# A change to a kernel

A Trainium2 kernel in raw Bass. Each change is traced through the code before it is run; then its result is given, and at the end why.

## The inputs

From the reference program:

~~~python
D_MODEL = 1024
BATCH = 1
SEQ = 128
DEPTH = 4
DEC_BATCH = 1
DEC_SEQ = 512
PAST_LEN = 128
GRID_W = 64
N_MIXERS = 3
N_GQA_LAYERS = (DEPTH + 2) // 3
N_DIFF_LAYERS = (DEPTH + 1) // 3
N_MLSTM_LAYERS = DEPTH // 3
HEAD_DIM = 64
Q_BLOCK = 128
ROPE_THETA = 10000.0
NORM_EPS = 1e-6
GQA_HEADS = 16
GQA_KV_HEADS = 4
GQA_GROUP = GQA_HEADS // GQA_KV_HEADS
GQA_Q_W = GQA_HEADS * HEAD_DIM
GQA_KV_W = GQA_KV_HEADS * HEAD_DIM
GQA_BRANCH = GQA_Q_W
GQA_IN = GQA_Q_W + 2 * GQA_KV_W + GQA_BRANCH
DIFF_HEADS = 8
DIFF_QK_W = DIFF_HEADS * 2 * HEAD_DIM
DIFF_V_DIM = 2 * HEAD_DIM
DIFF_BRANCH = DIFF_HEADS * DIFF_V_DIM
DIFF_IN = 2 * DIFF_QK_W + 2 * DIFF_BRANCH
MLSTM_INNER = 2 * D_MODEL
MLSTM_HEADS = 4
MLSTM_HEAD_DIM = MLSTM_INNER // MLSTM_HEADS
MLSTM_QKV_BLOCK = 4
MLSTM_N_BLOCKS = MLSTM_INNER // MLSTM_QKV_BLOCK
MLSTM_CONV_K = 4
MLSTM_CHUNK = 64
MLSTM_IN = 2 * MLSTM_INNER
kernel_name = "hybrid_diffusion_gqa_diff_mlstm_step"
~~~

The reference program's inputs, by name, type and shape:

~~~text
x_prompt: float32 [1, 128, 1024]
x_sample: float32 [1, 512, 1024]
cache_gqa_k: float32 [1, 2, 128, 4, 64]
cache_gqa_v: float32 [1, 2, 128, 4, 64]
cache_diff_k: float32 [1, 1, 128, 8, 2, 64]
cache_diff_v: float32 [1, 1, 128, 8, 128]
state_mlstm_C: float32 [1, 1, 2, 4, 512, 512]
state_mlstm_n: float32 [1, 1, 2, 4, 512]
state_mlstm_m: float32 [1, 1, 2, 4]
c: float32 [1, 1024]
c_ctx: float32 [1024]
norm_g: float32 [4, 1024]
w_mod: float32 [4, 1024, 3072]
b_mod: float32 [4, 3072]
gqa_w_in: float32 [2, 1024, 2560]
gqa_q_norm_g: float32 [2, 64]
gqa_k_norm_g: float32 [2, 64]
gqa_w_out: float32 [2, 1024, 1024]
diff_w_in: float32 [1, 1024, 4096]
diff_lambda_q1: float32 [1, 64]
diff_lambda_k1: float32 [1, 64]
diff_lambda_q2: float32 [1, 64]
diff_lambda_k2: float32 [1, 64]
diff_subln_g: float32 [1, 128]
diff_w_out: float32 [1, 1024, 1024]
mlstm_w_in: float32 [1, 1024, 4096]
mlstm_conv_w: float32 [1, 4, 2048]
mlstm_conv_b: float32 [1, 2048]
mlstm_w_q: float32 [1, 512, 4, 4]
mlstm_w_k: float32 [1, 512, 4, 4]
mlstm_w_v: float32 [1, 512, 4, 4]
mlstm_w_gate_f: float32 [1, 6144, 8]
mlstm_b_gate_f: float32 [1, 8]
mlstm_w_gate_b: float32 [1, 6144, 8]
mlstm_b_gate_b: float32 [1, 8]
mlstm_mh_norm_g: float32 [1, 2048]
mlstm_skip: float32 [1, 2048]
mlstm_w_out: float32 [1, 2048, 1024]
final_norm_g: float32 [1024]
~~~

## The kernel

This version passes the check below. Parts that the changes do not touch are left out, as marked.

~~~python
import math
from contextlib import ExitStack
import numpy as np
import concourse.bass as bass
from concourse import mybir
F32 = mybir.dt.float32
F32R = mybir.dt.float32r
ALU = mybir.AluOpType
ACT = mybir.ActivationFunctionType
AX = mybir.AxisListType
P = 128
D = 1024
KT = D // P
NP_, NS = 128, 512
T = NP_ + NS
PAST = 128
HD = 64
DEPTH = 4
EPS = 1e-6
SM = HD ** -0.5
AO = 192
TO = 128
QT = T // P
GQ_KV = 4
GQ_Q = 16
MI = 2048
MH = 4
MD = MI // MH
MB = MD // P
RAW, SPL = 3, 3
NEG = -1e30
class Seen:
    def __init__(self):
        self.count, self.per, self.marks, self.i = {}, {}, {}, None
# ... lines 35 to 37 left out
    def __call__(self, sem, by=1):
        self.count[sem.name] = self.count.get(sem.name, 0) + by
        return sem, self.value(sem.name, self.count[sem.name])
    def lend(self, buffer, sem, by=1):
        self.count[sem.name] = self.count.get(sem.name, 0) + by
        self.marks[buffer] = (sem, self.count[sem.name])
    def back(self, eng, buffer):
        if buffer in self.marks:
            sem, count = self.marks[buffer]
            eng.wait_ge(sem, self.value(sem.name, count))
# ... lines 48 to 71 left out
def build(nc, A, O, scratch, stop=4):
    kinds = ["gqa", "diff", "mlstm", "gqa"][:stop]
    with ExitStack() as ctx:
        def sb(name, shape, dt=F32, c=None):
            return (c or ctx).enter_context(nc.sbuf_tensor(name, shape, dt))
        def sem(name):
            return ctx.enter_context(nc.semaphore(name))
# ... lines 79 to 86 left out
        cols = sb("cols", [P, 3, P])
        cond = sb("cond", [P, 2 * KT])
        mod = sb("mod", [P, 24, 2])
        amul = sb("amul", [P, KT, 2])
# ... lines 91 to 97 stand in the diff
        FING, QG, KG, SUBG, LAM = 16, 24, 26, 28, 29
        CONVB, CONVW, MHG, SKIP = 0, 16, 80, 96
        att = ExitStack()
        yh = sb("yh", [P, KT, T], F32R, att)
        yl = sb("yl", [P, KT, T], F32R, att)
        z = sb("z", [P, 2, T], F32, att)
        kv = sb("kv", [P, T + PAST], F32, att)
        qn = sb("qn", [P, 2, T], F32, att)
        kst = sb("kst", [P, 2, 2, T + PAST], F32R, att)
        qst = sb("qst", [P, 4, T], F32R, att)
        vtm = sb("vtm", [P, QT + 1, P], F32, att)
        ck = sb("ck", [P, P], F32, att)
# ... lines 110 to 116 stand in the diff
        att.close()
        AW = 11 * P
        ml = ExitStack()
# ... lines 120 to 137 left out
        idle3 = sb("idle3", [P, 1], F32, ml)
# ... lines 139 to 164 left out
        back = ExitStack()
# ... lines 166 to 168 left out
        acc = [ctx.enter_context(nc.psum_tensor(f"acc{b}", [P, 1024], F32)) for b in range(2)]
        pt = ctx.enter_context(nc.psum_tensor("pt", [P, 1024], F32))
        ob = [ctx.enter_context(nc.psum_tensor(f"ob{b}", [P, 512], F32)) for b in range(2)]
# ... lines 172 to 174 left out
        proj_done = [sem(f"proj_done{s}") for s in range(SPL)]
        acc_full = [sem(f"acc_full{b}") for b in range(2)]
        acc_free = [sem(f"acc_free{b}") for b in range(2)]
        ob_full = [sem(f"ob_full{b}") for b in range(2)]
        ob_free = [sem(f"ob_free{b}") for b in range(2)]
# ... lines 180 to 205 left out
        NLAM, SUBS = 5, 6
# ... lines 207 to 211 left out
        MODS = {None: ((8, 8, 8), 2), "gqa": ((8, 8, 8), 1), "diff": ((0, 0, 24), 2), "mlstm": ((12, 12, 0), 1)}
        MO = 256
        steps = [(qt, j) for qt in range(QT) for j in range(2)]
        NST = len(steps)
# ... lines 216 to 297 left out
        def mlstm_pe(pe, seen, turn, buffer, project, mod_panel, pool_takes):
# ... lines 299 to 347 left out
            for n in range(6):
                src = crow[:, n * P:(n + 1) * P] if n < 5 else wirow[:, 0:P]
# ... lines 350 to 356 left out
            def head_b(h):
                pool_takes(1, 1)
                pe.wait_ge(*seen(bd_ready))
                for d in range(2):
                    for buf in (("pt",), ("ob0", "ob1"))[d]:
                        seen.back(pe, buf)
                    dst = (lambda o, w: pt[:, o:o + w]) if d == 0 else (lambda o, w: ob[o // 512][:, 0:w])
# ... lines 364 to 459 left out
            for r in range(2):
                pe.wait_ge(*seen(y_ready, KT))
                def outs(i, r=r):
                    for s in range(2):
                        project(s, *((hh, hl) if r == 0 else (yh, yl)), freed_by=x_ready)
                seen.repeat(pe, KT // 2, outs)
            for s in range(2):
                seen(raw_full[s], 32 * KT)
# ... lines 468 to 474 stand in the diff
                def silu(blk):
                    act.wait_ge(*seen(cv_ready))
                    act.activation(xc[:, blk, 0:P], cv[:, blk % 2, 0:P], ACT.Silu, bias=hcol[:, blk:blk + 1])
                    act.activation(xc[:, blk, P:T], cv[:, blk % 2, P + 2:T + 2], ACT.Silu, bias=hcol[:, blk:blk + 1]).then_inc(xc_done, 1)
                for blk in range(MB):
                    b, _ = use(False)
                    act.wait_ge(*seen(proj_done[blk % 2]))
                    act.copy(xm_at(blk, 0, P), acc[b][:, AO:AO + P])
                    act.copy(xm_at(blk, P, T), acc[b][:, AO + P:AO + T]).then_inc(xm_copied, 1)
# ... lines 484 to 493 left out
                act.dma_start(scratch["xm"][bass.ds(h, 1)].rearrange("a b p t -> p (a b) t"), xm[:, :, :]).then_inc(spill, 16)
                act.dma_start(scratch["xc"][bass.ds(h, 1)].rearrange("a b p t -> p (a b) t"), xc[:, :, :]).then_inc(spill, 16)
# ... lines 496 to 509 left out
            act.activation(r1[:, :], r1[:, :], ACT.Exp, scale=-1.0).then_inc(mact_step, 1)
            act.wait_ge(*seen(mact_step))
            act.activation(r1[:, :], r1[:, :], ACT.Ln, bias=ones[0:64, 0:1]).then_inc(ln_ready, 1)
# ... lines 513 to 515 left out
            act.activation(wirow[:, 0:P], crow[:, 0:P], ACT.Exp, bias=nml[:, 0:1]).then_inc(rows_ready, 1)
            use()
            def head_b(h):
                for u in range(3):
                    b, full = use()
                    act.wait_ge(*full)
                    if u < 2:
                        act.copy(mv[:, 2 * u:2 * u + 2, :], acc[b][:, :].rearrange("p (a c) -> p a c", a=2)).then_inc(qkv_copied, 1)
                    else:
                        act.copy(mv[:, 4, :], acc[b][:, 0:512])
                        act.copy(ktm[:, :], acc[b][:, 512:1024]).then_inc(qkv_copied, 1)
                for n in range(2):
                    for blk in range(MB):
# ... lines 529 to 532 left out
                        act.copy((mq, mk)[n][:, blk, :], acc[b][:, AO:AO + T]).then_inc(qkv_copied, 1)
                act.wait_ge(*seen(mdiag_ready, 2))
                for i in range(QT):
                    use()
                    for d in range(2):
                        c0, c1, _ = tri(d, i)
# ... lines 539 to 541 left out
                        bias = ccol[:, d, i:i + 1]
                        ins = act.activation(two[:, d, t0:t0 + P], mdg[:, d, t0:t0 + P], ACT.Exp, scale=-1.0, bias=bias)
                        o0, o1 = (t0 + P, c1) if d == 0 else (c0, t0)
                        if i and o1 > o0:
                            src = pt[:, o0 - P:o1 - P] if d == 0 else ob[0][:, o0 - P:o1 - P]
                            ins = act.activation(two[:, d, o0:o1], src, ACT.Exp, scale=-1.0, bias=bias)
                        ins.then_inc(d_full, 1)
                for d in range(2):
                    for n in range(2):
# ... lines 551 to 554 left out
                        act.copy((ht, two)[d][:, n, :], acc[b][:, AO:AO + T]).then_inc(bc_read, 1)
# ... lines 556 to 559 left out
                def state(d):
                    for u in range(2):
# ... lines 562 to 564 left out
                        act.copy(cst(u), acc[b][:, :].rearrange("p (a c) -> p a c", a=2)).then_inc(cst_copied, 1)
# ... lines 566 to 569 left out
                def gate(blk):
                    b, _ = use(False)
                    act.wait_ge(*seen(proj_done[blk % 2]))
                    act.activation(mq[:, blk, :], acc[b][:, AO:AO + T], ACT.Silu).then_inc(z_made, 1)
# ... lines 574 to 582 left out
                act.copy(nst(1), pt[0:1, 0:MD]).then_inc(n_copied, 1)
                act.wait_ge(*seen(n_copied))
                for d in range(2):
                    act.dma_start(O["mlstm_n"][0, 0, d][bass.ds(h, 1), :], nst(d)).then_inc(n_stored, 16)
                seen.lend("nst", n_stored, 32)
                act.wait_ge(*seen(centred))
                for blk in range(MB):
                    if blk >= 2:
                        act.wait_ge(*seen(msq_used))
                    act.activation(two[:, blk % 2, :], mk[:, blk, :], ACT.Square).then_inc(msq_full, 1)
# ... lines 593 to 599 stand in the diff
                act.dma_start(scratch["y"].rearrange("(h b) p t -> p h b t", b=MB)[:, bass.ds(h, 1), :, :].rearrange("p a b t -> p (a b) t"),
                              mk[:, :, :]).then_inc(y_spill, 16)
                seen.lend("y", y_spill, 16)
            seen.repeat(act, MH, head_b)
            for u in range(2):
                seen.back(act, ("cst", u))
            seen.back(act, "nst")
            for d in range(2):
# ... lines 608 to 614 stand in the diff
                    act.copy((hh, yh)[r][:, kt, :], yb[:, r, kt, :]).then_inc(yhi_ready, 1)
            seen(proj_done[0], KT)
            seen(proj_done[1], KT)
        def mlstm_dve(dve, seen, turn, use, step, add_gated):
# ... lines 619 to 705 left out
            def head_b(h):
# ... lines 707 to 713 left out
                for d in range(2):
                    mask = mc[:, (2 + d) * P:(3 + d) * P]
                    src = (pt[:, 0:512], pt[:, 512:640]) if d == 0 else (ob[0][:, :], ob[1][:, 0:P])
# ... lines 717 to 771 left out
                dve.wait_ge(*seen(mroot_ready))
# ... lines 773 to 783 left out
                dve.tensor_tensor(mk[:, :, :], mk[:, :, :], mq[:, :, :], ALU.mult).then_inc(ym_ready, 1)
# ... lines 785 to 800 left out
        def _(sp):
            seen = Seen()
            def panel(slot, parts, reader):
                seen.back(sp, ("raw", slot))
                for dst, src in parts:
                    sp.dma_start(dst, src).then_inc(raw_full[slot], 16)
                seen.lend(("raw", slot), reader[slot])
            def whole(slot, w, c, reader=w_full):
                v = w_at(w, c)
                panel(slot, [(raw[:, slot, 0:4, :], v[:, 0:4, :]), (raw[:, slot, 4:8, :], v[:, 4:8, :])], reader)
# ... lines 811 to 815 left out
            for dst, src in row_parts(rows, A):
                sp.dma_start(dst, src).then_inc(rows_in, 16)
            for t in range(QT):
                src = A["x_prompt"][0] if t == 0 else A["x_sample"][0, (t - 1) * P:t * P, :]
                seen.back(sp, ("xin", t % 2))
                sp.dma_start(xtile[t % 2], src.rearrange("p (a c) -> p a c", a=2)).then_inc(xin_full[t % 2], 16)
                seen.lend(("xin", t % 2), acc_full[t % 2])
            def mod_panel(layer, slot, c):
                if layer < DEPTH:
                    whole(slot, A["w_mod"][layer], c, raw_used)
# ... lines 826 to 829 left out
            for layer, kind in enumerate(kinds):
                j = layer // 3
                if layer == 3:
                    sp.wait_ge(x_ready, sum(XR[:3]))
                if kind == "gqa":
# ... lines 835 to 850 stand in the diff
                    wo = A["gqa_w_out"][j]
                elif kind == "diff":
                    w = A["diff_w_in"][0]
# ... lines 854 to 867 stand in the diff
                    wo = A["diff_w_out"][0]
                else:
                    mlstm_sp(sp, seen, whole, mod_panel)
                    continue
                def outs(i):
                    for s in range(2):
                        whole(s, wo, i * (2 * P) + s * P)
                seen.repeat(sp, KT // 2, outs)
# ... lines 876 to 886 stand in the diff
                seen.lend(("w", s), proj_done[s])
            def mod_panels(layer, counts):
                for s, n in enumerate(counts):
                    if layer < DEPTH:
# ... lines 891 to 906 left out
        def _(pe):
# ... lines 908 to 916 left out
            def project(s, hi=hh, lo=hl, ready=None, freed_by=acc_free):
                b = buffer(freed_by)
                pe.wait_ge(*seen(w_full[s]))
                for kt in range(KT):
                    if ready is not None:
                        pe.wait_ge(*seen(ready))
                    for n, (w, h) in enumerate(((wh, hi), (wh, lo), (wl, hi))):
                        for t, c in halves():
                            ins = pe.matmul(acc[b][:, c:c + 320], w[:, s, kt, :], h[:, kt, t:t + 320],
                                            start=kt == 0 and n == 0, stop=kt == KT - 1 and n == 2)
                ins.then_inc(proj_done[s], 1)
            def wide(lhsT, rhs, start=True, stop=True, b=None, parts=P):
                for t, c in halves():
                    ins = pe.matmul(acc[b][0:parts, c:c + 320], lhsT, rhs[:, t:t + 320], start=start, stop=stop)
                return ins
# ... lines 932 to 937 left out
            def mod_panel(layer, slot, n):
                if layer < DEPTH:
                    pe.wait_ge(*seen(raw_full[slot], 32))
                    for kt in range(KT):
                        ins = pe.matmul(ob[1][:, bass.ds(2 * n + MO, 2)], raw[:, slot, kt, :], cond[:, kt:2 * KT:KT],
                                        start=kt == 0, stop=kt == KT - 1, skip_group_check=True)
                    ins.then_inc(raw_used[slot], 1)
# ... lines 945 to 959 left out
            pe.matmul(ob[0][:, 0:1], ones[0:1, :], lamt[0:1, 4:5], start=True, stop=True).then_inc(lam_sent, 1)
            seen.lend("ob0", cols_ready)
            pe.wait_ge(*seen(cond_ready))
            def scores(k, qs, m):
                qt, _ = steps[k]
                b = buffer(None)
                q = qst[:, qs, qt * P:(qt + 1) * P]
                for c0, c1, o in ([(0, P, AO)] if qt == 0 else [(P, P + 320, AO), (P + 320, P + 640, AO + 320)]):
                    for n in range(2):
                        ins = pe.matmul(acc[b][:, o:o + c1 - c0], q, kst[:, m, n, c0:c1], start=n == 0, stop=n == 1)
                ins.then_inc(acc_full[b], 1)
            def turn_p(src, qt):
# ... lines 972 to 981 stand in the diff
                    ins = pe.matmul(ob[slot][:, 0:vals(0).shape[-1]], ht[:, slot, i * P:(i + 1) * P],
                                    vals(i if qt == 0 else i + 1), start=i == 0, stop=i == n - 1)
                ins.then_inc(ob_full[slot], 1)
                seen.lend(f"ob{slot}", last or ob_free[slot])
            def turn_out(end):
                b = buffer(yt_ready)
                for t in range(QT):
                    ins = pe.transpose(acc[b][:, TO + t * P:TO + (t + 1) * P], osb[:, t, :], ident)
                    if end and t == 0:
                        ins.then_inc(v_used, 1)
                ins.then_inc(acc_full[b], 1)
            def rotate(src):
                b = buffer(rot_read)
                pe.matmul(acc[b][:, 0:NS], perm, src[:, P:T], start=True, stop=True).then_inc(acc_full[b], 1)
            def head_sums(slot):
                b = buffer(nroot_ready)
                pe.wait_ge(*seen(sq_full))
                wide(half1, two[:, slot, :], b=b).then_inc(acc_full[b], 1)
            def gqa_group(g, layer):
                first = seen.i is None
                pool_takes(2, 2, 1)
                project(2, ready=h_ready if first else None)
                project(0)
# ... lines 1005 to 1037 stand in the diff
            def diff_head(n, layer):
                first = seen.i is None
                pool_takes(2, 2)
# ... lines 1041 to 1051 stand in the diff
                    ins = pe.transpose(acc[b][:, TO + t * P:TO + (t + 1) * P], qn[:, 1, t * P:(t + 1) * P], ident)
                ins.then_inc(acc_full[b], 1)
                b = buffer(tm_ready)
                pe.transpose(acc[b][:, 0:P], kv[:, 0:P], ident).then_inc(acc_full[b], 1)
# ... lines 1056 to 1063 stand in the diff
                    pe.wait_ge(*seen(e_ready, 2))
# ... lines 1065 to 1076 stand in the diff
                turn_out(True)
            def mod_turn(i):
                for s in range(6):
                    mod_panel(0, s % RAW, i * 6 + s)
# ... lines 1081 to 1102 left out
        def _(act):
            seen, turn = Seen(), Turns()
            def use(full=True):
                b = turn()
                return (b, seen(acc_full[b])) if full else (b, None)
            def wide(b, rows=P):
                return acc[b][0:rows, AO:AO + T]
            act.wait_ge(eps_set, 1)
            act.wait_ge(*seen(cols_ready))
            act.activation(cond[:, :], cols[:, 1, 0:16], ACT.Silu).then_inc(cond_ready, 1)
            act.wait_ge(*seen(lam_sum))
            act.activation(lamt[0:1, 2:4], lamt[0:1, 0:2], ACT.Exp).then_inc(lam_exp, 1)
            for t in range(QT):
                b, full = use()
                act.wait_ge(*full)
                act.copy(x[:, :, t * P:(t + 1) * P], acc[b][:, :].rearrange("p (k c) -> p k c", c=P)).then_inc(x_in, 1)
            def norm_squares():
                for kt in range(KT):
                    if kt >= 2:
                        act.wait_ge(*seen(sq_used))
                    act.activation(two[:, kt % 2, :], x[:, kt, :], ACT.Square).then_inc(sq_full, 1)
# ... lines 1124 to 1130 stand in the diff
                    s = kt % 2
                    act.wait_ge(*seen(xr_full))
                    if kt >= 2:
                        act.wait_ge(*seen(h_ready))
                    act.activation(ht[:, s, 0:P], two[:, s, 0:P], ACT.Identity, bias=mod[:, kt, 0:1], scale=amul[:, kt, 0:1])
                    act.activation(ht[:, s, P:T], two[:, s, P:T], ACT.Identity, bias=mod[:, kt, 1:2], scale=amul[:, kt, 1:2]).then_inc(xr_used, 1)
# ... lines 1137 to 1151 stand in the diff
                act.copy(yh[:, n:n + 1, :] if isinstance(n, int) else yh[:, bass.ds(n, 1), :],
                         comb[:, :].rearrange("p (a t) -> p a t", a=1)).then_inc(yhi_ready, 1)
            width = lambda qt: P if qt == 0 else T
            def gqa_group(g, j=0):
                def squares(s, slot, dst):
                    b, _ = use(False)
# ... lines 1158 to 1167 stand in the diff
                    act.activation(z[:, s, :], wide(b), ACT.Silu).then_inc(acc_free[b], 1)
                squares(2, 0, kv[:, 0:T])
# ... lines 1170 to 1183 stand in the diff
                seen.back(act, "kp")
                act.copy(vtm[:, 0:QT, HD:P], acc[b][:, TO:TO + T].rearrange("p (a c) -> p a c", a=QT)[:, :, HD:P])
                act.copy(kp[:, 0:HD], acc[b][:, TO:TO + HD])
                act.copy(kv[0:HD, T:T + PAST], acc[b][0:HD, TO + T:TO + T + P]).then_inc(tm_ready, 1)
                act.wait_ge(*seen(tm_ready))
                act.dma_start(O["gqa_k"][0, j].rearrange("t h d -> t (h d)")[:, bass.ds(g * HD, HD)], kp[:, 0:HD]).then_inc(store_k, 16)
                act.dma_start(O["gqa_v"][0, j].rearrange("t h d -> t (h d)")[:, bass.ds(g * HD, HD)], vtm[:, 0, HD:P]).then_inc(store_v, 16)
# ... lines 1191 to 1193 left out
                act.copy(kst[0:HD, 0, 0, :], kv[0:HD, :])
                act.copy(kst[HD:P, 0, 0, :], kv[0:HD, :]).then_inc(hi_ready, 1)
                seen(qk_scaled, 2)
                for blk in range(2):
# ... lines 1198 to 1221 stand in the diff
                act.copy(vtm[:, 0:QT, :], acc[b][:, TO:TO + T].rearrange("p (a c) -> p a c", a=QT)).then_inc(tm_ready, 1)
                b, full = use()
                act.wait_ge(*full)
                seen.back(act, "kp")
                act.copy(kp[:, :], acc[b][:, 0:P]).then_inc(tm_ready, 1)
                b, full = use()
                act.wait_ge(*full)
                act.copy(kv[:, T:T + PAST], acc[b][:, 0:P]).then_inc(tm_ready, 1)
                act.wait_ge(*seen(tm_ready, 3))
                act.dma_start(O["diff_k"][0, 0].rearrange("t h a d -> t (h a d)")[:, bass.ds(n * P, P)], kp[:, :]).then_inc(store_k, 16)
                act.dma_start(O["diff_v"][0, 0].rearrange("t h d -> t (h d)")[:, bass.ds(n * P, P)], vtm[:, 0, :]).then_inc(store_v, 16)
# ... lines 1233 to 1235 left out
                act.copy(qst[0:HD, 0, :], qn[0:HD, 0, :])
                act.copy(qst[HD:P, 1, :], qn[HD:P, 0, :]).then_inc(hi_ready, 1)
                act.wait_ge(*seen(qk_turned))
                for m in range(2):
# ... lines 1240 to 1259 stand in the diff
            for layer, kind in enumerate(kinds):
                if layer:
                    act.wait_ge(*seen(x_ready, XR[layer - 1]))
# ... lines 1263 to 1272 left out
            for t in range(QT):
# ... lines 1274 to 1276 left out
                act.copy(xtile[t % 2], acc[b][:, :].rearrange("p (a c) -> p a c", a=2)).then_inc(out_ready, 1)
                act.wait_ge(*seen(out_ready))
                dst = O["y_prompt"][0] if t == 0 else O["y_sample"][0, (t - 1) * P:t * P, :]
                act.dma_start(dst.rearrange("p (a c) -> p a c", a=2), xtile[t % 2]).then_inc(y_stored[t % 2], 16)
# ... lines 1281 to 1285 left out
        def _(dve):
            seen, turn = Seen(), Turns()
            def use(full=True):
                b = turn()
                return (b, seen(acc_full[b])) if full else (b, None)
            def step(ins):
                ins.then_inc(dve_step, 1)
                dve.wait_ge(*seen(dve_step))
            def wide(b, rows=P):
                return acc[b][0:rows, AO:AO + T]
# ... lines 1296 to 1304 left out
            dve.tensor_reduce(lamt[0:1, 0:2], lamr[0:1, 0:4:2, :], AX.X, ALU.add).then_inc(lam_sum, 1)
            dve.wait_ge(*seen(lam_exp))
            dve.scalar_tensor_tensor(out=lamt[0:1, 4:5], in0=lamt[0:1, 3:4], scalar=-L1, in1=lamt[0:1, 2:3],
                                     op0=ALU.add, op1=ALU.subtract).then_inc(lam_ready, 1)
            dve.wait_ge(*seen(lam_sent))
            dve.tensor_copy(lamt[:, NLAM:NLAM + 1], ob[0][:, 0:1]).then_inc(cols_ready, 1)
            seen(cols_ready)
            dve.tensor_scalar(lamt[:, SUBS:SUBS + 1], cols[:, 1, SUBG:SUBG + 1], 1.0 - L1, None, ALU.mult).then_inc(dve_step, 1)
# ... lines 1313 to 1315 left out
            def modulation(layer):
                counts, last = MODS[kinds[layer - 1] if layer else None]
# ... lines 1318 to 1328 left out
            def rest(kt):
                dve.wait_ge(*seen(ht_full))
                dve.tensor_tensor(hl[:, kt, :], ht[:, kt % 2, :], hh[:, kt, :].bitcast(F32), ALU.subtract).then_inc(h_ready, 1)
            def normalise():
                use()
                dve.wait_ge(*seen(root_ready))
                step(dve.reciprocal(rinv[:, :], rinv[:, :]))
                for kt in range(KT):
                    if kt >= 2:
                        dve.wait_ge(*seen(xr_used))
                    dve.tensor_tensor(two[:, kt % 2, :], x[:, kt, :], rinv[:, :], ALU.mult).then_inc(xr_full, 1)
# ... lines 1340 to 1343 left out
            def rope(src, n):
                b, full = use()
                dve.wait_ge(*full)
                dve.tensor_tensor(rinv[0:n, 0:NS], acc[b][0:n, 0:NS], cs[0:n, 1, :], ALU.mult).then_inc(rot_read, 1)
                step(dve.tensor_tensor(src[0:n, P:T], src[0:n, P:T], cs[0:n, 0, :], ALU.mult))
                dve.wait_ge(*seen(rot_read))
                dve.tensor_tensor(src[0:n, P:T], src[0:n, P:T], rinv[0:n, 0:NS], ALU.add).then_inc(qk_turned, 1)
                dve.wait_ge(*seen(qk_turned))
            def minus(out, a, high):
                return dve.tensor_tensor(out, a, high.bitcast(F32), ALU.subtract)
# ... lines 1354 to 1361 stand in the diff
                dve.tensor_copy(ht[:, slot, 0:n], pt[:, TO:TO + n]).then_inc(pts_dve, 1)
            def y_rest(n, factor):
                b, full = use()
# ... lines 1365 to 1373 left out
                minus(yl[:, at, :], comb[:, :].rearrange("p (a t) -> p a t", a=1), yh[:, at, :]).then_inc(y_ready, 1)
            width = lambda qt: P if qt == 0 else T
            def gqa_group(g, j=0):
                def scaled(slot, n, data, gain):
                    dve.wait_ge(*seen(nroot_ready))
# ... lines 1379 to 1399 stand in the diff
                for blk in range(2):
                    dve.wait_ge(*seen(hi_ready))
                    minus(qst[HD:P, 2 * blk, :], qn[0:HD, blk, :], qst[0:HD, 2 * blk, :])
                    ins = minus(qst[0:HD, 2 * blk + 1, :], qn[HD:P, blk, :], qst[HD:P, 2 * blk + 1, :])
                ins.then_inc(st_ready, 1)
                def output(k):
                    qt, head = steps[k]
                    step(dve.reciprocal(st[:, k % 4, 3:4], st[:, k % 4, 2:3]))
                    dve.wait_ge(*seen(ob_full[k % 2]))
                    dve.tensor_scalar(osb[:, qt, head * HD:(head + 1) * HD], ob[k % 2][:, 0:HD], st[:, k % 4, 3:4], None,
                                      ALU.mult).then_inc(ob_free[k % 2], 1)
                for blk in range(2):
# ... lines 1412 to 1420 stand in the diff
                    y_rest((g * 2 + blk, blk), None)
            def diff_head(n):
                use(False)
# ... lines 1424 to 1434 stand in the diff
                dve.wait_ge(*seen(hi_ready))
                for m in range(2):
                    for half in (0, HD):
                        at = slice(HD * m, HD * m + HD)
                        ins = minus(kst[half:half + HD, m, 1, :], kv[at, :], kst[at, m, 0, :])
# ... lines 1440 to 1463 stand in the diff
                for t in range(QT):
                    ins = dve.tensor_scalar(osb[:, t, :], osb[:, t, :], oss[:, t:t + 1], None, ALU.mult)
                ins.then_inc(o_scaled, 1)
                y_rest((n, 0), lamt[:, SUBS:SUBS + 1])
            def add_gated(s, n):
                b, _ = use(False)
                dve.wait_ge(*seen(proj_done[s]))
# ... lines 1471 to 1492 left out
            dve.wait_ge(*seen(root_ready))
# ... lines 1494 to 1537 left out
def kernel(**inputs):
# ... lines 1539 to 1542 left out
    for name, a in {**inputs, "consts": constants()}.items():
        arrays[f"in_{name}"] = a = np.ascontiguousarray(a)
        A[name] = nc.dram_tensor(f"in_{name}", a.shape, mybir.dt.from_np(a.dtype), kind="ExternalInput").ap()
    O = {n: nc.dram_tensor(f"out_{n}", s, F32, kind="ExternalOutput").ap() for n, s in _OUTS.items()}
# ... lines 1547 to 1551 left out
~~~

## The check

Each version is built for the chip and then run in the instruction-level simulator with its race detector on. The run must end, and the outputs must be finite and agree with the reference within bounds. A version can fail by a data race, a semaphore race, a deadlock, NaN or inf, wrong values, a read of memory that it has not written, or a refusal by the build. The simulator fills memory that was never written with NaN and refuses most reads of bytes that still belong to an earlier tile.

## Change 1, to the kernel above

~~~diff
--- before.py
+++ after.py
@@ -91,7 +91,7 @@
         rinv = sb("rinv", [P, T])
         two = sb("two", [P, 2, T])
         ht = sb("ht", [P, 2, T])
-        eps = sb("eps", [P, 1])
+        eps = sb("eps", [P, 2])
         idle = sb("idle", [P, 1])
         cs = sb("cs", [P, 2, NS])
         NORMG = 96
@@ -110,7 +110,7 @@
         kp = sb("kp", [P, P], F32, att)
         comb = sb("comb", [P, T], F32, att)
         osb = sb("osb", [P, QT, P], F32, att)
-        st = sb("st", [P, 4, 8], F32, att)
+        st = sb("st", [P, 4, 16], F32, att)
         lamr = sb("lamr", [P, 4, HD], F32, att)
         lamt = sb("lamt", [P, 8], F32, att)
         oss = sb("oss", [P, 8], F32, att)
@@ -468,7 +468,7 @@
         def mlstm_act(act, seen, turn, use):
             seen.back(act, "vtm0")
             seen.back(act, "kp")
-            act.copy(idle3[:, :], eps[:, :]).then_inc(m_begin, 1)
+            act.copy(idle3[:, :], eps[:, 0:1]).then_inc(m_begin, 1)
             def head_a(h):
                 seen.back(act, "xmc")
                 seen.back(act, "spill")
@@ -593,7 +593,7 @@
                 seen(msq_used)
                 b, full = use()
                 act.wait_ge(*full)
-                act.activation(rinv[:, :], acc[b][:, AO:AO + T], ACT.Sqrt, bias=eps[:, :], scale=1.0 / MD).then_inc(mroot_ready, 1)
+                act.activation(rinv[:, :], acc[b][:, AO:AO + T], ACT.Sqrt, bias=eps[:, 0:1], scale=1.0 / MD).then_inc(mroot_ready, 1)
                 gate(2)
                 gate(3)
                 act.wait_ge(*seen(ym_ready))
@@ -608,7 +608,7 @@
                 col = P - 1 if d == 0 else 0
                 act.dma_start(O["mlstm_m"][0, 0, d].rearrange("(h a) -> h a", a=1), mnew[32 * d:32 * d + MH, 0:1]).then_inc(m_stored, 16)
             act.wait_ge(m_stored, 32)
-            act.copy(idle3[:, :], eps[:, :]).then_inc(m_end, 1)
+            act.copy(idle3[:, :], eps[:, 0:1]).then_inc(m_end, 1)
             for r in range(2):
                 act.wait_ge(yb_full[r], 16)
                 for kt in range(KT):
@@ -835,16 +835,16 @@
                     w = A["gqa_w_in"][j]
                     ckd, cvd = (A[f"cache_gqa_{n}"][0, j].rearrange("t h d -> t (h d)") for n in "kv")
                     def group(g):
-                        seen.back(sp, "ck")
-                        sp.dma_start(ck[:, 0:HD], ckd[:, bass.ds(g * HD, HD)]).then_inc(cache_full, 16)
-                        sp.dma_start(ck[:, HD:P], cvd[:, bass.ds(g * HD, HD)]).then_inc(cache_full, 16)
-                        seen.lend("ck", v_used)
                         panel(2, [(raw[:, 2, :, 0:HD], w_at(w, g * HD + GQ_Q * HD, HD)),
                                   (raw[:, 2, :, HD:P], w_at(w, g * HD + (GQ_Q + GQ_KV) * HD, HD))], w_full)
                         whole(0, w, g * (2 * P))
                         whole(1, w, g * (2 * P) + P)
                         whole(0, w, g * (2 * P) + (GQ_Q + 2 * GQ_KV) * HD)
+                        seen.back(sp, "ck")
                         whole(1, w, g * (2 * P) + (GQ_Q + 2 * GQ_KV) * HD + P)
+                        sp.dma_start(ck[:, 0:HD], ckd[:, bass.ds(g * HD, HD)]).then_inc(cache_full, 16)
+                        sp.dma_start(ck[:, HD:P], cvd[:, bass.ds(g * HD, HD)]).then_inc(cache_full, 16)
+                        seen.lend("ck", v_used)
                         for s in range(6):
                             mod_panel(layer + 1, (2, 0, 1)[s % 3], g * (6 * P) + s * P)
                     seen.repeat(sp, GQ_KV, group)
@@ -854,14 +854,13 @@
                     ckd = A["cache_diff_k"][0, 0].rearrange("t h a d -> t (h a d)")
                     cvd = A["cache_diff_v"][0, 0].rearrange("t h d -> t (h d)")
                     def head(n):
-                        seen.back(sp, "ck")
+                        for s, c in enumerate((0, D, 2 * D, 3 * D)):
+                            if s == 3:
+                                seen.back(sp, "ck")
+                            whole(s % 2, w, n * P + c)
                         sp.dma_start(ck[:, :], ckd[:, bass.ds(n * P, P)]).then_inc(cache_full, 16)
-                        for s, c in enumerate((0, D, 2 * D, 3 * D)):
-                            whole(s % 2, w, n * P + c)
-                        seen.back(sp, "vc")
                         sp.dma_start(vtm[:, QT, :], cvd[:, bass.ds(n * P, P)]).then_inc(vc_full, 16)
-                        seen.lend("vc", v_used)
-                        seen.marks["ck"] = seen.marks["vc"]
+                        seen.lend("ck", v_used)
                         for s in range(3):
                             mod_panel(layer + 1, 2, n * (3 * P) + s * P)
                     seen.repeat(sp, KT, head)
@@ -876,11 +875,12 @@
         @block.gpsimd
         def _(pool):
             seen = Seen()
-            pool.memset(eps[:, :], EPS).then_inc(eps_set, 1)
+            pool.memset(eps[:, 0:1], EPS)
+            pool.memset(eps[:, 1:2], EPS / SM ** 2).then_inc(eps_set, 1)
             def split(s):
                 pool.wait_ge(*seen(raw_full[s], 32))
                 seen.back(pool, ("w", s))
-                pool.tensor_tensor(idle[:, :], eps[:, :], eps[:, :], ALU.add)
+                pool.tensor_tensor(idle[:, :], eps[:, 0:1], eps[:, 0:1], ALU.add)
                 pool.tensor_copy(wh[:, s], raw[:, s]).then_inc(pool_step, 1)
                 pool.wait_ge(*seen(pool_step))
                 pool.tensor_tensor(wl[:, s], raw[:, s], wh[:, s].bitcast(F32), ALU.subtract).then_inc(w_full[s], 1)
@@ -972,10 +972,11 @@
                 for i in range(1 if qt == 0 else 5):
                     ins = pe.transpose(pt[:, TO + i * P:TO + (i + 1) * P], src[:, i * P:(i + 1) * P], ident)
                 ins.then_inc(pt_full, 1)
-            def values(slot, qt, vals, last=None):
+            def copied(qt):
                 pe.wait_ge(*seen(pts_dve))
                 if qt > 0:
                     pe.wait_ge(*seen(pts_act))
+            def values(slot, qt, vals, last=None):
                 seen.back(pe, f"ob{slot}")
                 n = 1 if qt == 0 else 5
                 for i in range(n):
@@ -1005,33 +1006,38 @@
                 head_sums(0)
                 project(1)
                 head_sums(1)
+                head_sums(0)
                 project(0)
-                pe.wait_ge(*seen(qk_scaled))
-                rotate(kv)
-                head_sums(0)
-                project(1)
-                for blk in range(2):
+                for src in (kv, qn[:, 0], qn[:, 1]):
                     pe.wait_ge(*seen(qk_scaled))
-                    rotate(qn[:, blk])
+                    rotate(src)
                 b = buffer(tm_ready)
                 for t in range(QT):
                     pe.transpose(acc[b][:, TO + t * P:TO + (t + 1) * P], kv[:, t * P:(t + 1) * P], ident)
                 pe.wait_ge(*seen(cache_full, 32))
                 pe.transpose(acc[b][:, TO + T:TO + T + P], ck[:, :], ident).then_inc(acc_full[b], 1)
+                project(1)
                 pe.wait_ge(*seen(st_ready))
+                def outputs(k):
+                    values(k % 2, steps[k][0], lambda t: vtm[:, t, HD:P] if t < QT else ck[:, HD:P])
                 for blk in range(2):
                     scores(0, 2 * blk, 0)
                     scores(1, 2 * blk + 1, 0)
                     for k in range(NST):
                         pe.wait_ge(*seen(p_ready))
-                        turn_p(two[:, k % 2], steps[k][0])
                         if k + 2 < NST:
                             scores(k + 2, 2 * blk + k % 2, 0)
-                        if k in (1, 5, 7):
-                            m = 3 * blk + k // 3
+                        if k:
+                            copied(steps[k - 1][0])
+                        turn_p(two[:, k % 2], steps[k][0])
+                        if k in (2, 6, 8):
+                            m = 3 * blk + (k - 1) // 3
                             seen.back(pe, "ob1")
                             mod_panel(layer + 1, (2, 0, 1)[m % 3], g * 6 + m)
-                        values(k % 2, steps[k][0], lambda t: vtm[:, t, HD:P] if t < QT else ck[:, HD:P])
+                        if k:
+                            outputs(k - 1)
+                    copied(steps[-1][0])
+                    outputs(NST - 1)
                     for o in range(2):
                         seen.back(pe, f"ob{o}")
                     turn_out(blk == 1)
@@ -1041,11 +1047,9 @@
                 for name, s in (("q", 0), ("k", 1), ("v", 0)):
                     project(s, ready=h_ready if first and name == "q" else None, freed_by=raw_copied)
                     seen.marks[name] = seen.marks[("acc", (turn.k - 1) % 2)]
-                seen.back(pe, "q")
-                rotate(qn[:, 0])
-                project(1)
-                seen.back(pe, "k")
-                rotate(kv)
+                for name, src in (("q", qn[:, 0]), ("k", kv)):
+                    seen.back(pe, name)
+                    rotate(src)
                 b = buffer(tm_ready)
                 seen.back(pe, "v")
                 for t in range(QT):
@@ -1056,8 +1060,15 @@
                 b = buffer(tm_ready)
                 pe.wait_ge(*seen(cache_full, 16))
                 pe.transpose(acc[b][:, 0:P], ck[:, :], ident).then_inc(acc_full[b], 1)
+                project(1)
                 pe.wait_ge(*seen(st_ready))
                 pe.wait_ge(*seen(vc_full, 16))
+                def outputs(qt):
+                    copied(qt)
+                    if qt in (1, 3):
+                        seen.back(pe, "ob1")
+                        mod_panel(layer + 1, 2, n * 3 + qt // 2)
+                    values(qt % 2, qt, lambda t: vtm[:, t, :], osb_ready if qt == QT - 1 else None)
                 scores(0, 0, 0)
                 scores(1, 1, 1)
                 for qt in range(QT):
@@ -1065,12 +1076,11 @@
                     if qt + 1 < QT:
                         scores(2 * qt + 2, 0, 0)
                         scores(2 * qt + 3, 1, 1)
+                    if qt:
+                        outputs(qt - 1)
                     pe.wait_ge(*seen(comb_ready))
                     turn_p(comb, qt)
-                    if qt in (1, 3):
-                        seen.back(pe, "ob1")
-                        mod_panel(layer + 1, 2, n * 3 + qt // 2)
-                    values(qt % 2, qt, lambda t: vtm[:, t, :], osb_ready if qt == QT - 1 else None)
+                outputs(QT - 1)
                 seen.back(pe, "ob1")
                 mod_panel(layer + 1, 2, n * 3 + 2)
                 pe.wait_ge(*seen(o_scaled))
@@ -1124,7 +1134,7 @@
                 seen(sq_used)
                 b, full = use()
                 act.wait_ge(*full)
-                act.activation(rinv[:, :], wide(b), ACT.Sqrt, bias=eps[:, :], scale=1.0 / D).then_inc(root_ready, 1)
+                act.activation(rinv[:, :], wide(b), ACT.Sqrt, bias=eps[:, 0:1], scale=1.0 / D).then_inc(root_ready, 1)
             def modulate():
                 act.wait_ge(*seen(mod_ready))
                 for kt in range(KT):
@@ -1137,15 +1147,14 @@
                     act.wait_ge(*seen(xr_used))
                     act.copy(hh[:, kt, :], ht[:, s, :]).then_inc(ht_full, 1)
                 seen(h_ready, 2)
-            def numerators(k, w, ready=p_ready):
+            def numerators(k, w, ready=p_ready, into=two):
                 b, full = use()
                 act.wait_ge(*seen(nb_ready))
-                act.activation(two[:, k % 2, 0:w], acc[b][:, AO:AO + w], ACT.Exp, bias=st[:, k % 4, 1:2], scale=SM,
+                act.activation(into[:, k % 2, 0:w], acc[b][:, AO:AO + w], ACT.Exp, bias=st[:, k % 4, 1:2], scale=1.0,
                                accum_out=st[:, k % 4, 2:3]).then_inc(ready, 1)
             def turned(slot, qt):
-                full = seen(pt_full)
+                act.wait_ge(*seen(pt_full))
                 if qt > 0:
-                    act.wait_ge(*full)
                     act.copy(ht[:, slot, BM:T], pt[:, TO + BM:TO + T]).then_inc(pts_act, 1)
             def y_high(n):
                 act.wait_ge(*seen(yt_ready))
@@ -1158,10 +1167,11 @@
                     act.wait_ge(*seen(proj_done[s]))
                     act.activation(two[:, slot, :], wide(b), ACT.Square).then_inc(sq_full, 1)
                     act.copy(dst, wide(b)).then_inc(acc_free[b], 1)
-                def root(slot, n):
+                def root(slot, n, by=0):
                     b, full = use()
                     act.wait_ge(*full)
-                    act.activation(ht[0:n, slot, :], wide(b, n), ACT.Sqrt, bias=eps[0:n, :], scale=1.0 / HD).then_inc(nroot_ready, 1)
+                    act.activation(ht[0:n, slot, :], wide(b, n), ACT.Sqrt, bias=eps[0:n, by:by + 1],
+                                   scale=1.0 / HD / (SM ** 2 if by else 1)).then_inc(nroot_ready, 1)
                 def gate(s):
                     b, _ = use(False)
                     act.wait_ge(*seen(proj_done[s]))
@@ -1170,14 +1180,12 @@
                 squares(0, 1, qn[:, 0, :])
                 root(0, HD)
                 squares(1, 0, qn[:, 1, :])
-                root(1, P)
+                root(1, P, 1)
+                act.wait_ge(*seen(qk_scaled))
+                root(0, P, 1)
                 gate(0)
-                use()
-                act.wait_ge(*seen(qk_scaled))
-                root(0, P)
-                gate(1)
-                use()
-                use()
+                for _ in range(3):
+                    use()
                 b, full = use()
                 act.wait_ge(*full)
                 seen.back(act, "vtm0")
@@ -1198,24 +1206,23 @@
                     act.wait_ge(*seen(qk_turned))
                     act.copy(qst[0:HD, 2 * blk, :], qn[0:HD, blk, :])
                     act.copy(qst[HD:P, 2 * blk + 1, :], qn[HD:P, blk, :]).then_inc(hi_ready, 1)
+                gate(1)
                 for blk in range(2):
                     numerators(0, P)
+                    numerators(1, P)
                     for k in range(NST):
-                        if k + 1 < NST:
-                            numerators(k + 1, width(steps[k + 1][0]))
                         turned(k % 2, steps[k][0])
+                        if k + 2 < NST:
+                            numerators(k + 2, width(steps[k + 2][0]))
                     use()
                     y_high(g * 2 + blk)
             def diff_head(n):
-                for s, dst in ((0, qn[:, 0, :]), (1, kv[:, 0:T]), (0, qn[:, 1, :])):
+                q = qn[:, 0, :]
+                for s, dst in ((0, q), (1, kv[:, 0:T]), (0, qn[:, 1, :])):
                     b, _ = use(False)
                     act.wait_ge(*seen(proj_done[s]))
-                    act.copy(dst, wide(b)).then_inc(raw_copied, 1)
-                use()
-                b, _ = use(False)
-                act.wait_ge(*seen(proj_done[1]))
-                act.activation(z[:, 0, :], wide(b), ACT.Silu).then_inc(acc_free[b], 1)
-                use()
+                    act.activation(dst, wide(b), ACT.Copy, scale=SM if dst is q else 1.0).then_inc(raw_copied, 1)
+                use(), use()
                 b, full = use()
                 act.wait_ge(*full)
                 seen.back(act, "vtm0")
@@ -1240,20 +1247,24 @@
                     act.copy(kst[0:HD, m, 0, :], kv[HD * m:HD * m + HD, :])
                     ins = act.copy(kst[HD:P, m, 0, :], kv[HD * m:HD * m + HD, :])
                 ins.then_inc(hi_ready, 1)
+                b, _ = use(False)
+                act.wait_ge(*seen(proj_done[1]))
+                act.activation(z[:, 0, :], wide(b), ACT.Silu).then_inc(acc_free[b], 1)
                 numerators(0, P, e_ready)
                 numerators(1, P, e_ready)
                 for qt in range(QT):
-                    act.wait_ge(*seen(comb_ready))
+                    if qt:
+                        turned((qt - 1) % 2, qt - 1)
                     if qt + 1 < QT:
-                        numerators(2 * qt + 2, T, e_ready)
-                        numerators(2 * qt + 3, T, e_ready)
-                    turned(qt % 2, qt)
+                        for m in range(2):
+                            numerators(2 * qt + 2 + m, T, e_ready, (two, qn)[(qt + 1) % 2])
+                turned((QT - 1) % 2, QT - 1)
                 act.wait_ge(*seen(osb_ready))
                 for t in range(QT):
                     ins = act.activation(two[:, 0, t * P:(t + 1) * P], osb[:, t, :], ACT.Square, accum_out=oss[:, t:t + 1])
                 ins.then_inc(act_step, 1)
                 act.wait_ge(*seen(act_step))
-                act.activation(oss[:, 0:QT], oss[:, 0:QT], ACT.Sqrt, bias=eps[:, :], scale=1.0 / P).then_inc(oroot_ready, 1)
+                act.activation(oss[:, 0:QT], oss[:, 0:QT], ACT.Sqrt, bias=eps[:, 0:1], scale=1.0 / P).then_inc(oroot_ready, 1)
                 use()
                 y_high(n)
             act.wait_ge(*seen(x_in, QT))
@@ -1354,8 +1365,7 @@
             def stats(k, w):
                 b, full = use()
                 dve.wait_ge(*full)
-                step(dve.tensor_reduce(st[:, k % 4, 0:1], acc[b][:, AO:AO + w], AX.X, ALU.max))
-                dve.tensor_scalar(st[:, k % 4, 1:2], st[:, k % 4, 0:1], -SM, None, ALU.mult).then_inc(nb_ready, 1)
+                dve.tensor_reduce(st[:, k % 4, 1:2], acc[b][:, AO:AO + w], AX.X, ALU.max, negate=True).then_inc(nb_ready, 1)
             def turned(slot, qt):
                 n = P if qt == 0 else BM
                 dve.wait_ge(*seen(pt_full))
@@ -1379,21 +1389,16 @@
                     step(dve.reciprocal(ht[0:n, slot, :], ht[0:n, slot, :]))
                     dve.scalar_tensor_tensor(out=data, in0=data, scalar=cols[0:n, 1, gain + j:gain + j + 1], in1=ht[0:n, slot, :],
                                              op0=ALU.mult, op1=ALU.mult).then_inc(qk_scaled, 1)
-                use(False)
-                use(False)
-                use()
-                use(False)
-                use()
-                use(False)
+                for full in (False, False, True, False, True, True, False):
+                    use(full)
                 scaled(0, HD, kv[0:HD, 0:T], KG)
                 scaled(1, P, qn[:, 0, :], QG)
                 rope(kv, HD)
-                use()
-                use(False)
                 scaled(0, P, qn[:, 1, :], QG)
                 rope(qn[:, 0], P)
                 rope(qn[:, 1], P)
                 use()
+                use(False)
                 dve.wait_ge(*seen(hi_ready))
                 minus(kst[0:HD, 0, 1, :], kv[0:HD, :], kst[0:HD, 0, 0, :])
                 minus(kst[HD:P, 0, 1, :], kv[0:HD, :], kst[0:HD, 0, 0, :])
@@ -1412,9 +1417,9 @@
                     stats(0, P)
                     stats(1, P)
                     for k in range(NST):
-                        turned(k % 2, steps[k][0])
                         if k + 2 < NST:
                             stats(k + 2, width(steps[k + 2][0]))
+                        turned(k % 2, steps[k][0])
                         if k:
                             output(k - 1)
                     output(NST - 1)
@@ -1424,11 +1429,9 @@
                 use(False)
                 use(False)
                 rope(qn[:, 0], P)
+                rope(kv, P)
+                use(), use(), use()
                 use(False)
-                rope(kv, P)
-                use()
-                use()
-                use()
                 dve.wait_ge(*seen(hi_ready))
                 minus(qst[HD:P, 0, :], qn[0:HD, 0, :], qst[0:HD, 0, :])
                 minus(qst[0:HD, 1, :], qn[HD:P, 0, :], qst[HD:P, 1, :])
@@ -1440,24 +1443,25 @@
                 ins.then_inc(st_ready, 1)
                 def output(qt):
                     dve.wait_ge(*seen(ob_full[qt % 2]))
-                    dve.tensor_copy(osb[:, qt, :], ob[qt % 2][:, 0:P]).then_inc(osb_ready if qt == QT - 1 else ob_free[qt % 2], 1)
+                    dve.tensor_scalar(osb[:, qt, :], ob[qt % 2][:, 0:P], st[:, 2 * (qt % 2), 4 + qt:5 + qt], None, ALU.mult).then_inc(osb_ready if qt == QT - 1 else ob_free[qt % 2], 1)
                 stats(0, P)
                 stats(1, P)
                 for qt in range(QT):
-                    w, k = width(qt), 2 * qt
+                    w, k, e = width(qt), 2 * (qt % 2), (two, qn)[qt % 2]
+                    if qt:
+                        turned((qt - 1) % 2, qt - 1)
                     dve.wait_ge(*seen(e_ready, 2))
-                    dve.reciprocal(st[:, k % 4, 3:4], st[:, k % 4, 2:3])
-                    step(dve.reciprocal(st[:, k % 4 + 1, 3:4], st[:, k % 4 + 1, 2:3]))
-                    step(dve.tensor_scalar(st[:, k % 4 + 1, 4:5], st[:, k % 4 + 1, 3:4], lamt[:, NLAM:NLAM + 1], None, ALU.mult))
-                    step(dve.tensor_scalar(two[:, 1, 0:w], two[:, 1, 0:w], st[:, k % 4 + 1, 4:5], None, ALU.mult))
-                    dve.scalar_tensor_tensor(out=comb[:, 0:w], in0=two[:, 0, 0:w], scalar=st[:, k % 4, 3:4], in1=two[:, 1, 0:w],
+                    step(dve.reciprocal(st[:, k:k + 2, 4 + qt:5 + qt], st[:, k:k + 2, 2:3]))
+                    step(dve.scalar_tensor_tensor(out=st[:, k + 1, 10 + qt:11 + qt], in0=st[:, k + 1, 4 + qt:5 + qt], scalar=lamt[:, NLAM:NLAM + 1],
+                                                  in1=st[:, k, 2:3], op0=ALU.mult, op1=ALU.mult))
+                    dve.scalar_tensor_tensor(out=comb[:, 0:w], in0=e[:, 1, 0:w], scalar=st[:, k + 1, 10 + qt:11 + qt], in1=e[:, 0, 0:w],
                                              op0=ALU.mult, op1=ALU.add).then_inc(comb_ready, 1)
                     if qt + 1 < QT:
-                        stats(k + 2, T)
-                        stats(k + 3, T)
-                    turned(qt % 2, qt)
+                        stats(2 * qt + 2, T)
+                        stats(2 * qt + 3, T)
                     if qt:
                         output(qt - 1)
+                turned((QT - 1) % 2, QT - 1)
                 output(QT - 1)
                 dve.wait_ge(*seen(oroot_ready))
                 step(dve.reciprocal(oss[:, 0:QT], oss[:, 0:QT]))
~~~

### Trace

1. Diff in order.
- `eps` becomes `[P, 2]`, `st` becomes `[P, 4, 16]`; the shown `eps` readers take column 0.
- SP moves the `ck` loads behind the gate panel; diff drops the "vc" mark.
- Pool sets two eps columns.
- PE: `copied` leaves `values`; gqa reorders `head_sums`, rotates and `project(1)`, and runs `outputs(k-1)` behind `turn_p(k)`; diff does likewise.
- ACT: exp scale 1.0, q scaled earlier, `root(..., by)`, gates moved, odd diff numerators into `qn`.
- DVE: `stats` is one negated max, `use` lists follow the new order, and diff combines unnormalised terms with `st` columns 4 to 8 and 10 to 14.

2. Space and eps. `st` grows by 128 bytes per partition and `eps` by 4. Pool's first memset has no increment; does `eps_set` cover it? Each Pool core runs its share of both memsets in order, and the Trainium skill (GPSIMD reference) completes an instruction only when all cores are done. The second completion therefore implies the first.

3. Scaling. `by=1` gives sqrt(sum/64/SM² + EPS/SM²), the old root divided by SM, so its reciprocal carries SM into q. k keeps `by=0`. For diff, `dst is q` holds only for the first tuple entry, so only q gets SM. `negate=True` writes -max, matching the exp scale of 1.0. Values agree.

4. gqa accumulator turns, from base 0. PE: P2 b0, P0 b1, HS b0, P1 b1, HS b0, HS b1, P0 b0, three rotates b1 b0 b1, transposes b0, P1 b1: 12. ACT: squares b0, squares b1, root b0, squares b1, root b0, root b1, gate b0, three `use()`, transposes b0, gate(1) b1. DVE: F F T F T T F, ropes b1 b0 b1, `use()`, `use(False)`. All three agree in buffer and in whether `acc_full` is counted.

5. Third root writes `ht` slot 0. ACT first waits `qk_scaled` 1, set after DVE scaled kv from that slot. The third `scaled` waits `nroot_ready` 3. `two` slot 0 is rewritten by squares only after root(0) waited for the first head sum. PE rotates wait `qk_scaled` 1, 2, 3; DVE does scale, scale, rope(kv), scale, rope, rope. rope(kv) needs only count 1 from PE, so there is no cycle. ACT totals 1 + 2 = 3 on `qk_scaled`.

6. SP. Does waiting for "ck" before the fifth panel block? The mark is `v_used` of the previous group, raised in its last `turn_out`; PE has already taken all six modulation panels (k=2, 6, 8 give m=0, 1, 2, then 3, 4, 5). Nothing before that `turn_out` needs the new panel. PE needs `ck` before `project(1)`, while SP's fifth panel needs raw slot 1 freed by Pool's first slot-1 split, which needs only the previous group's projection. No cycle. In diff, `vtm[:, QT, :]` is read by `values` before the same `turn_out(True)`, so the "ck" mark protects it; one lend per head matches one increment.

7. gqa loop, k=0, 1, 5, 9. k=0: p_ready(0), scores(2), turn_p(0). k=1: scores(3), `copied` for 0, turn_p(1), outputs(0). Is `pt` overwritten while being read? `copied` waits `pts_dve` and, for qt>0, `pts_act` first; k=0 of the second block follows `copied(steps[-1][0])`. Does `turned(k)` overwrite `ht` slot k%2 under values(k-2)? That was issued before turn_p(k); matmuls complete in program order (Trainium skill, TensorE), so pt_full(k) covers it. k=9: no scores, turn_p(9), outputs(8), then outputs(9). Closed.

8. `two` and `st` in gqa. numerators(k+2) writes `two` slot k%2 after ACT's `turned(k)` waits pt_full(k), now also when qt is 0. Its accumulator row is (k+2)%4; output(k-2), which read it, ran at DVE trip k-1, before stats(k+2) at trip k raises nb_ready. scores(k+2) reuses its bank after p_ready(k), and ACT had nb_ready, so both readers are through.

9. ob banks. outputs(k-1) waits ob_free of k-3, given in DVE trip k-2. Modulation at k=2, 6, 8 precedes slot-1 values 1, 5, 7, after backing "ob1". Its `start` clears bits while no group is open there. PE is not left writing a bank DVE reads.

10. Diff turns. PE: three projections, two rotates, three transposes, P1: 9. ACT and DVE likewise 9, with index 8 uncounted on both. scores(0) takes b0 behind tm_ready, scores(1) b1 behind acc_free from the late gate.

11. Diff numerators into `qn`. For qt=1 ACT writes both halves; are q and v still needed? PE's v transposes were waited for through acc_full. DVE's `minus` reads of q precede st_ready, then scores, then acc_full. qt=2 writes `two` after `turned(0, 0)`, hence after comb_ready(0). qt=3 writes `qn` after pt_full(1). The next head overwrites `qn` after qt=4 is turned. DVE selects `(two, qn)[qt % 2]`, matching ACT.

12. Diff cycle check, qt=1. ACT trip 0 makes e(1) after DVE stats(2), stats(3), which follow comb(0). PE takes e(1), scores 4 and 5, `copied(0)` (DVE and ACT turn 0 at trip 1 start), values(0), waits comb(1), turns. DVE's output(0) waits ob_full(0), already issued. At qt=4 the final `turned` follows comb(4), then output(4) and osb_ready. comb(qt) is rewritten only after pt_full(qt-1).

13. Diff arithmetic. Columns 4+qt hold 1/s0 and 1/s1; column 10+qt of row k+1 is NLAM·s0/s1; comb = e0 + that·e1, and output multiplies by 1/s0. This equals the old formula. Each dependent small operation is wrapped in `step`; columns are unique per qt, so output(qt-1) reads an untouched value. The maximum column is 14, below 16. Operands are one-row or two-row `[P, ·, 1]` views in SBUF, legal for Vector.

14. Hidden lines may name "vc" or use `eps[:, :]`; they do not decide anything here. The riskiest access is the qt=2 exp write into `two`, closed by ACT's `turned((qt - 1) % 2, qt - 1)` waiting pt_full. No fault stands, so a pass is forecast.

Verdict before the run: it passes the check (chance of passing: 88 in 100).

### Result

The version passed the check.

## Why change 1 passed

A near version failed with a data race:

~~~text
RaceCondition: Single-core race (core 0)
WRITE(st) without proper synchronization with prior op READ(st) which is DVE instruction #513, but this WRITE is only synchronized with DVE instructions through #512.
Prior Instruction I-11466 : DVE TensorScalarPtr wait:S[ob_full0]>=41 out=[dt.float32@osb_set:[[640, 128], [1, 128]]] in=[dt.float32@ob0_set:[[512, 128], [1, 128]], dt.float32@st_set+3:[[32, 128], [1, 1]]] op0=AluOpType.mult reverse0=False op1=AluOpType.bypass reverse1=False apply_transpose=False is_tensor_scalar_addr=False is_scalar_tensor_tensor=False is_tensor_tensor_scan=False negate_second_output=False  update:S[ob_free0]++1
[cut]
~~~

From that version to this one:

~~~diff
--- before.py
+++ after.py
@@ -111,5 +111,5 @@
         comb = sb("comb", [P, T], F32, att)
         osb = sb("osb", [P, QT, P], F32, att)
-        st = sb("st", [P, 4, 8], F32, att)
+        st = sb("st", [P, 4, 16], F32, att)
         lamr = sb("lamr", [P, 4, HD], F32, att)
         lamt = sb("lamt", [P, 8], F32, att)
@@ -1444,5 +1444,5 @@
                 def output(qt):
                     dve.wait_ge(*seen(ob_full[qt % 2]))
-                    dve.tensor_scalar(osb[:, qt, :], ob[qt % 2][:, 0:P], st[:, 2 * (qt % 2), 3:4], None, ALU.mult).then_inc(osb_ready if qt == QT - 1 else ob_free[qt % 2], 1)
+                    dve.tensor_scalar(osb[:, qt, :], ob[qt % 2][:, 0:P], st[:, 2 * (qt % 2), 4 + qt:5 + qt], None, ALU.mult).then_inc(osb_ready if qt == QT - 1 else ob_free[qt % 2], 1)
                 stats(0, P)
                 stats(1, P)
@@ -1452,8 +1452,8 @@
                         turned((qt - 1) % 2, qt - 1)
                     dve.wait_ge(*seen(e_ready, 2))
-                    step(dve.reciprocal(st[:, k:k + 2, 3:4], st[:, k:k + 2, 2:3]))
-                    step(dve.scalar_tensor_tensor(out=st[:, k + 1, 4:5], in0=st[:, k + 1, 3:4], scalar=lamt[:, NLAM:NLAM + 1],
+                    step(dve.reciprocal(st[:, k:k + 2, 4 + qt:5 + qt], st[:, k:k + 2, 2:3]))
+                    step(dve.scalar_tensor_tensor(out=st[:, k + 1, 10 + qt:11 + qt], in0=st[:, k + 1, 4 + qt:5 + qt], scalar=lamt[:, NLAM:NLAM + 1],
                                                   in1=st[:, k, 2:3], op0=ALU.mult, op1=ALU.mult))
-                    dve.scalar_tensor_tensor(out=comb[:, 0:w], in0=e[:, 1, 0:w], scalar=st[:, k + 1, 4:5], in1=e[:, 0, 0:w],
+                    dve.scalar_tensor_tensor(out=comb[:, 0:w], in0=e[:, 1, 0:w], scalar=st[:, k + 1, 10 + qt:11 + qt], in1=e[:, 0, 0:w],
                                              op0=ALU.mult, op1=ALU.add).then_inc(comb_ready, 1)
                     if qt + 1 < QT:
~~~

In `diff_head`, `output(qt - 1)` now reads a reciprocal from `st`, and it runs at the end of DVE trip `qt`. Its completion raises `ob_free`, which DVE does not wait for before the reciprocal of trip `qt + 1`. `k = 2 * (qt % 2)` then returns to the row just read.

The near version kept one column, `3:4`. Its message names the read `st_set+3` with `wait:S[ob_full0]>=41`. Four GQA groups raise `ob_full0` 4 × 2 × 5 = 40 times, so this is `output(0)` of the first diff head. The overwriting instruction is cut off; it is likely the reciprocal at `qt` = 2. DVE's `e_ready` wait there reaches back only to `stats(5)`, issued just before `output(0)`, which fits "through #512" against read #513.

Here the reciprocal writes `4 + qt:5 + qt` (columns 4 to 8) and the product goes to `10 + qt:11 + qt` (10 to 14), inside the widened 16. No trip overwrites an earlier trip's reciprocal or product; columns 1 and 2 are still reused, as before. Across heads, the last output raises `osb_ready`, ACT waits for it and raises `oroot_ready`, and DVE waits for that.

The rule comes from the message: between two DVE instructions, an overwrite must be synchronised with the prior read even though both are on one engine. The older kernel escaped because its diff `output` was a `tensor_copy` that read no `st`.

On a chip. No chip run of this version is shown, and a pass in the simulator leaves that open.

The trace in hindsight. The forecast was right. Step 13 decided it: "columns are unique per qt, so output(qt-1) reads an untouched value". It did not ask what orders that read before a later write, nor follow the columns into the next head. Step 14 put the greatest risk in the exp write to `two`, while the near run failed on `st`.

Step 1 is false: "the shown `eps` readers take column 0". `root` reads `eps[0:n, by:by + 1]`, which is column 1 for its two `by=1` calls; step 3 uses this correctly. Its "diff does likewise" is false too: gqa issues `outputs(k - 1)` behind `turn_p` of trip k, but diff issues `outputs(qt - 1)` before the `comb_ready` wait and `turn_p(comb, qt)`, as step 12 has it.

The pass settles step 14's doubt that left-out lines might still name "vc" or the whole `eps`, as far as the check goes.

To carry over. When a delayed consumer starts reading a small per-trip operand, find the wait that covers its completion before the slot is rewritten, on the same engine too; failing that, check that each trip has its own column and that a wait covers the next outer iteration.
